# A change to a kernel

A Trainium2 kernel in Tile for eight cores. Each change is traced through the code before it is run; then its result is given, and at the end why.

## The inputs

From the reference program:

~~~python
D_MODEL = 1024
BATCH = 1
SEQ = 2048
DEPTH = 1
MIX_WIDTH = D_MODEL
ATT_WIDTH = MIX_WIDTH // 2
POOL_WIDTH = MIX_WIDTH - ATT_WIDTH
HEAD_DIM = 64
N_Q_HEADS = ATT_WIDTH // HEAD_DIM
N_KV_HEADS = 2
Q_PER_KV = N_Q_HEADS // N_KV_HEADS
KV_WIDTH = N_KV_HEADS * HEAD_DIM
Q_BLOCK = 128
GRID_W = 64
AXIS_ROPE_DIM = HEAD_DIM // 2
ROPE_THETA = 10000.0
POOL_WINDOWS = (2, 4, 8, 16)
N_POOL_GROUPS = len(POOL_WINDOWS)
POOL_GROUP_DIM = POOL_WIDTH // N_POOL_GROUPS
IN_PROJ_WIDTH = ATT_WIDTH + 2 * KV_WIDTH + POOL_WIDTH
D_FF = 2816
CONV_W = 3
N_MOD = 6
EPS = 1e-6
kernel_name = "hybrid_gqa_pool_convffn_adaln_block"
_drawn_inputs = setup_float32
def setup_float32(seed: int = 0) -> dict:
    key = jax.random.key(0)
    ks = jax.random.split(key, 16)
    f32 = jnp.float32
    nrm = lambda k, shape, s: jax.random.normal(k, shape, f32) * s
    return {
        "x": nrm(ks[0], (BATCH, SEQ, D_MODEL), 1.0),
        "c": nrm(ks[1], (BATCH, D_MODEL), 1.0),
        "w_ada": nrm(ks[2], (DEPTH, D_MODEL, N_MOD * D_MODEL), 0.5 * D_MODEL ** -0.5),
        "b_ada": nrm(ks[3], (DEPTH, N_MOD * D_MODEL), 0.01),
        "norm1_g": 1.0 + nrm(ks[4], (DEPTH, D_MODEL), 0.02),
        "w_in": nrm(ks[5], (DEPTH, D_MODEL, IN_PROJ_WIDTH), D_MODEL ** -0.5),
        "q_norm_g": 1.0 + nrm(ks[6], (DEPTH, HEAD_DIM), 0.02),
        "k_norm_g": 1.0 + nrm(ks[7], (DEPTH, HEAD_DIM), 0.02),
        "w_pool": nrm(ks[8], (DEPTH, N_POOL_GROUPS, POOL_GROUP_DIM, POOL_GROUP_DIM), POOL_GROUP_DIM ** -0.5),
        "pool_scale": 1.0 + nrm(ks[9], (DEPTH, POOL_WIDTH), 0.1),
        "w_out": nrm(ks[10], (DEPTH, MIX_WIDTH, D_MODEL), MIX_WIDTH ** -0.5),
        "norm2_g": 1.0 + nrm(ks[11], (DEPTH, D_MODEL), 0.02),
        "w_up": nrm(ks[12], (DEPTH, D_MODEL, 2 * D_FF), D_MODEL ** -0.5),
        "conv_w": nrm(ks[13], (DEPTH, CONV_W, 2 * D_FF), CONV_W ** -0.5),
        "conv_b": nrm(ks[14], (DEPTH, 2 * D_FF), 0.01),
        "w_down": nrm(ks[15], (DEPTH, D_FF, D_MODEL), D_FF ** -0.5),
    }
def setup_float32(seed=0):
    import zlib
    import numpy as np
    out = dict(_drawn_inputs(seed))
    spreads = {}
    factors = {'b_ada': 5.252,
     'norm1_g': 8.0,
     'q_norm_g': 8.0,
     'k_norm_g': 8.0,
     'pool_scale': 2.97,
     'norm2_g': 8.0,
     'conv_b': 34.441}
    for name, (base, spread) in spreads.items():
        noise = np.random.default_rng([zlib.crc32(name.encode()), seed]).standard_normal(out[name].shape)
        drawn = base * np.exp(spread * noise) if base else spread * noise
        out[name] = __import__('jax').numpy.asarray(drawn.astype(out[name].dtype))
    for name, factor in factors.items():
        out[name] = (out[name] * factor).astype(out[name].dtype)
    return out
def setup_inputs():
    return {k: jnp.asarray(v).astype(jnp.bfloat16) for k, v in setup_float32(0).items()}
~~~

## The kernel

This version passes the check below. Parts that the changes do not touch are left out, as marked.

~~~python
import numpy as np
import concourse.bass as bass
from concourse import mybir
from concourse.libnrt import PhysicalAddress, get_dma_mask_from_physical, logical_to_physical_core_id
F32 = mybir.dt.float32
BF = mybir.dt.bfloat16
FH = mybir.dt.float16
ACT = mybir.ActivationFunctionType
ALU = mybir.AluOpType
AX = mybir.AxisListType
NC = 8
T = 2048
D = 1024
TL = T // NC
KC = D // 128
DFF = 2816
MF = DFF // 128
EPS = 1e-6
GRP = [list(range(NC))]
WINS = (2, 4, 8, 16)
MA = 16
WARM = 18
MSC = 128.0
MSC2 = float(np.array([MSC, MSC], np.float16).view(np.float32)[0])
def input_shard_spec():
    sh = ("core_a", "core_b", "hbm")
    return {"c": (None, sh), "w_ada": (None, sh, None)}
ORDER = list(range(0, 64)) + list(range(192, 256)) + list(range(64, 192))
def _table():
# ... lines 30 to 32 left out
    inv = (1.0 / (np.float32(10000.0) ** (np.arange(0, 32, 2, dtype=np.float32) / np.float32(32)))).astype(np.float32)
    ar, ac = row[:, None] * inv[None], col[:, None] * inv[None]
    cr, sr, cc, sc = np.cos(ar), np.sin(ar), np.cos(ac), np.sin(ac)
    rope = np.concatenate([cr, cr, cc, cc, -sr, sr, -sc, sc], axis=1).astype(np.float32)
    order = np.array(ORDER)
    tab = np.zeros((NC, 128, 384), np.float32)
# ... lines 39 to 57 left out
def kernel(tc, ins, outs):
# ... lines 59 to 62 left out
    band_d = nc.inline_tensor(bands, name="const_band")
    bandh_d = nc.inline_tensor(bands_h, name="const_band_h")
    sync_dep = mybir.DependencyInfo(mybir.DependencyClass.Sync, mybir.DependencyReason.DATA)
    def after(inst, prev):
        tc.add_manual_dep(inst.ins, prev.ins.name, sync_dep, reason="order of loads")
        return inst
    with (
        tc.sbuf_pool(name="c", bufs=1) as cp,
        tc.sbuf_pool(name="xw", bufs=1, reuse_waits="tile") as xp,
        tc.sbuf_pool(name="uw", bufs=1, reuse_waits="tile") as up_,
    ):
        pid = nc.sync.partition_id()
# ... lines 75 to 79 left out
        ep = ep_cm.__enter__()
        def banks(tag, n, bufs):
            return lambda name=tag, dt=F32: pp.tile([128, n * (512 if dt == F32 else 1024)], dt, name=name, tag=tag, bufs=bufs)
        psA, psB, psV, psT = banks("a", 2, 2), banks("b", 1, 2), banks("v", 1, 1), banks("t", 1, 1)
        mk = ep.tile([128, TL], FH, name="mk")
        mva = ep.tile([128, 2, 2, 65], BF, name="mva")
        KA = xp.tile([128, NC, 2, TL], FH, name="KA", offset=32768)
        VA = ep.tile([128, NC, 260], BF, name="VA")
        qA = [ep.tile([128, 4, 2, 128], FH, name=f"qA{t}") for t in range(2)]
        zt = [ep.tile([128, 128], FH, name=f"z{i}") for i in range(2)]
        hx = cp.tile([128, 10, 16], BF, name="hx")
        mhalf = cp.tile([128, 8], F32, name="mhalf")
        def constants():
            nc.vector.memset(mhalf[:], -0.5)
            nc.vector.memset(mva[:], 1.0)
            for t in range(2):
                nc.vector.memset(qA[t][64:128, :, 0, :], 0.0)
                nc.vector.memset(qA[t][0:64, :, 1, :], 0.0)
                nc.vector.memset(zt[t][:], 0.0)
                nc.vector.memset(hx[:, 9 * t, :], 0.0)
        x = ins["x"]
        one = cp.tile([128, 1], F32, name="one")
        nc.vector.memset(one[:], 1.0)
        warm = cp.tile([128, 1], F32, name="warm")
        nc.scalar.activation(warm[:], one[:], ACT.Exp)
        constants()
        c_sb = cp.tile([128, 1], BF, name="c_sb")
        nc.sync.dma_start(out=c_sb[:], in_=ins["c"][:, :].rearrange("o p -> p o"))
        wa = xp.tile([128, 6 * D], BF, name="wa", offset=0)
        nc.sync.dma_start(out=wa[:, 0 : 2 * D], in_=ins["w_ada"][0, :, 0 : 2 * D])
        xt = [cp.tile([128, D], BF, name=f"xt{i}") for i in range(2)]
        xh = cp.tile([16, D], BF, name="xh")
        tab = cp.tile([128, 384], F32, name="tab")
        base = nc.sync.snap(pid * TL)
        nc.sync.dma_start(out=xt[0][0:64, :], in_=x[0, bass.ds(base, 64), :])
        nc.sync.dma_start(out=xt[0][64:128, :], in_=x[0, bass.ds(base + 192, 64), :])
        nc.sync.dma_start(out=xt[1][:, :], in_=x[0, bass.ds(base + 64, 128), :])
        nc.scalar.dma_start(out=tab[:], in_=tab_d[bass.ds(nc.scalar.snap(pid_a * 128), 128), :])
        hl = nc.scalar.snap((pid_a * TL + (T - 8)) % T)
        hr = nc.scalar.snap((pid_a * TL + TL) % T)
        nc.scalar.dma_start(out=xh[0:8, :], in_=x[0, bass.ds(hl, 8), :])
        nc.scalar.dma_start(out=xh[8:16, :], in_=x[0, bass.ds(hr, 8), :])
        idf = tab[:, 0:128]
        rope = tab[:, 128:384].rearrange("p (t c) -> p t c", t=2)
        r1 = cp.tile([68, 128], BF, name="r1")
        r2 = cp.tile([128, 128], BF, name="r2")
        r3 = cp.tile([48, 128], BF, name="r3")
        gqk = cp.tile([128, 2, 64], BF, name="gqk")
        cwr = ins["conv_w"][0].flatten().rearrange("(a b) -> a b", b=128)
        rows = lambda a: a.rearrange("(a b) -> a b", b=128)
        nc.gpsimd.dma_start(out=r1[0:48, :], in_=rows(ins["b_ada"][0, :]))
        nc.gpsimd.dma_start(out=r1[48:56, :], in_=rows(ins["norm1_g"][0, :]))
        nc.gpsimd.dma_start(out=r1[56:64, :], in_=rows(ins["norm2_g"][0, :]))
        nc.gpsimd.dma_start(out=r1[64:68, :], in_=rows(ins["pool_scale"][0, :]))
        nc.gpsimd.dma_start(out=gqk[:, 1, :], in_=ins["k_norm_g"][0:1, :].to_broadcast([128, 64]))
        nc.gpsimd.dma_start(out=gqk[:, 0, :], in_=ins["q_norm_g"][0:1, :].to_broadcast([128, 64]))
        wi = xp.tile([128, KC, 1280], BF, name="wi", offset=12288)
        wiv = ins["w_in"][0].rearrange("(k p) n -> p k n", p=128)
        nc.sync.dma_start(out=wi[:, :, 512:768], in_=wiv[:, :, 512:768])
        ce = cp.tile([128, 1], F32, name="ce")
        nc.scalar.activation(ce[:], c_sb[:], ACT.Exp, scale=-1.0)
        nc.vector.tensor_scalar(ce[:], ce[:], 1e38, 1.0, ALU.min, ALU.add)
        cr = cp.tile([128, 1], F32, name="cr")
        nc.vector.reciprocal(cr[:], ce[:])
        ca = cp.tile([128, 1], FH, name="ca")
        nc.vector.tensor_mul(ca[:], c_sb[:], cr[:])
        nc.vector.memset(KA[64:128, :, 0, :].bitcast(F32), MSC2)
        nc.vector.memset(KA[0:64, :, 1, :].bitcast(F32), MSC2)
        idh = cp.tile([128, 128], FH, name="idh")
        nc.vector.tensor_copy(idh[:], idf)
        idb = cp.tile([128, 128], BF, name="idb")
        nc.vector.tensor_copy(idb[:], idf)
        sel = cp.tile([8, 8, 128], FH, name="sel")
        nc.gpsimd.tensor_copy(sel[:], idf[0:8, 0:8].unsqueeze(2).to_broadcast([8, 8, 128]))
        mods = cp.tile([128, 48], F32, name="mods")
        ptl = cp.tile([128, 48], F32, name="ptl")
        pta = [cp.tile([128, NC, 16], F32, name="pta0"), cp.tile([128, NC, 32], F32, name="pta1")]
        def ada_mm(i):
            lo, hi = ((0, 16), (16, 48))[i]
            ps = psV("ada")
            for t in range(lo, hi):
                nc.tensor.matmul(ps[:, t : t + 1], lhsT=wa[:, t * 128 : (t + 1) * 128], rhs=ca[:], start=True, stop=True)
            (nc.vector.tensor_copy if i == 0 else nc.scalar.copy)(ptl[:, lo:hi], ps[:, lo:hi])
        def ada_ag(i):
            lo, hi = ((0, 16), (16, 48))[i]
            with tc.collective(replica_groups=GRP, shared_outs=[pta[i][:]], sems=1) as cc:
                inc = cc.remote_dma_broadcast_einops(pta[i][:], ptl[:, lo:hi], remote_sem=cc.sems[0], repeat="R p f -> S p R f")
                trig = cc.last_trigger
                cc.wait_inc(cc.sems[0], inc, acquire=[pta[i][:]])
            return trig
        def ada_sum(i):
            lo, hi = ((0, 16), (16, 48))[i]
            nc.vector.tensor_reduce(mods[:, lo:hi], pta[i][:].rearrange("p r t -> p t r"), AX.X, ALU.add)
            nc.vector.tensor_add(mods[:, lo:hi], mods[:, lo:hi], cols[:, lo:hi])
        cols = cp.tile([128, 68], F32, name="cols")
        cwc = cp.tile([128, 176], F32, name="cwc")
        pst = psT("rt", BF)
        nc.tensor.transpose(pst[:, 0:68], r1[:, :], idb[0:68, 0:68])
        nc.vector.tensor_copy(cols[:], pst[:, 0:68])
        ada_mm(0)
        wps = psA("warm")
        for i in range(WARM):
            nc.tensor.matmul(wps[:, 0:256], lhsT=wa[:, 0:128], rhs=wa[:, 0:256], start=True, stop=True)
        trig = ada_ag(0)
        ada_sum(0)
        for o in (0, 256):
            after(nc.sync.dma_start(out=wi[:, :, o : o + 256], in_=wiv[:, :, o : o + 256]), trig)
        after(nc.sync.dma_start(out=wa[:, 2 * D : 6 * D], in_=ins["w_ada"][0, :, 2 * D : 6 * D]), trig)
        for o in (768, 1024):
            after(nc.sync.dma_start(out=wi[:, :, o : o + 256], in_=wiv[:, :, o : o + 256]), trig)
        band = up_.tile([128, 2, 4, TL], FH, name="band", offset=57344)
        bandh = up_.tile([16, 4, TL], FH, name="bandh", offset=61440)
        after(nc.sync.dma_start(out=band[:], in_=band_d[bass.ds(nc.sync.snap(pid * 128), 128), :].rearrange("p (t g q) -> p t g q", t=2, g=4)), trig)
        after(nc.sync.dma_start(out=bandh[:], in_=bandh_d[bass.ds(nc.sync.snap(pid * 16), 16), :].rearrange("p (g q) -> p g q", g=4)), trig)
        wpl = cp.tile([128, 4, 128], BF, name="wpl")
        after(nc.sync.dma_start(out=wpl[:], in_=ins["w_pool"][0].rearrange("g c d -> c g d")), trig)
        n1, n2 = cols[:, 48:56], cols[:, 56:64]
        psc, cvb = cols[:, 64:68], cwc[:, 132:176]
        a1 = cp.tile([128, 8], F32, name="a1")
        nc.vector.scalar_tensor_tensor(a1[:], mods[:, 8:16], 1.0, n1, ALU.add, ALU.mult)
        b1 = mods[:, 0:8]
        if True:
            def rstd_of(ms, name, w=1, parts=128):
                r = ep.tile([128, w], F32, name=name)
                nc.vector.tensor_scalar(r[0:parts], ms, EPS, None, ALU.add)
                nc.gpsimd.tensor_tensor(r[0:parts], r[0:parts], mhalf[0:parts, 0:w], ALU.pow)
                return r
            hT = up_.tile([128, KC, 272], FH, name="hT", offset=49152)
            psx = [psB(f"xT{i}", FH)[:].rearrange("p (k c) -> p k c", k=4) for i in range(2)]
            psh = psV("xTh", FH)
            xn0 = None
            for i, (xx, p) in enumerate(((xt[0], 128), (xt[1], 128), (xh, 16))):
                ms = ep.tile([128, 1], F32, name=f"ms{i}")
                sq = ep.tile([128, D], BF, name="sq", bufs=1, tag="sq")
                nc.scalar.activation(sq[0:p], xx[0:p, :], ACT.Square, scale=1.0 / 32, accum_out=ms[0:p])
                r = rstd_of(ms[0:p], f"n1_{i}", 1, p)
                xn = ep.tile([128, D], FH, name="xn", bufs=2 if i < 2 else 1, tag="xn" if i < 2 else "xnh")
                nc.vector.tensor_scalar(xn[0:p], xx[0:p, :], r[0:p], None, ALU.mult)
                xn0 = xn if i == 0 else xn0
                for k in range(KC):
                    o = psx[k // 4][:, k % 4, i * 128 : (i + 1) * 128] if i < 2 else psh[:, k * 128 : k * 128 + p]
                    nc.tensor.transpose(o, xn[0:p, k * 128 : (k + 1) * 128], idh[0:p, 0:p])
            hraw = ep.tile([128, KC, 16], F32, name="hraw")
            nc.vector.tensor_copy(hraw[:], psh[:].rearrange("p (k c) -> p k c", k=KC)[:, :, 0:16])
            wps = psA("warm")
            for i in range(12):
                nc.tensor.matmul(wps[:, 0:256], lhsT=idh[:], rhs=xn0[:, 0:256], start=True, stop=True)
            rg = cp.tile([128, 2, 2, 2, 64], F32, name="rg")
            gf = cp.tile([128, 2, 64], F32, name="gf")
            nc.gpsimd.tensor_copy(gf[:, 1, :], gqk[:, 1, :])
            nc.gpsimd.tensor_scalar(gf[:, 0, :], gqk[:, 0, :], 0.125, 0.0, ALU.mult, ALU.add)
            for z in (1, 0):
                for t in range(2):
                    nc.gpsimd.tensor_mul(rg[:, t, z, 0, :], rope[:, t, 0:64], gf[:, z, :])
                    sv = rope[:, t, 64:128].rearrange("p (a b i) -> p a b i", a=2, b=2)
                    gv = gf[:, z, :].rearrange("p (a b i) -> p a b i", a=2, b=2)
                    ov = rg[:, t, z, 1, :].rearrange("p (a b i) -> p a b i", a=2, b=2)
                    for b in range(2):
                        nc.gpsimd.tensor_mul(ov[:, :, b, :], sv[:, :, b, :], gv[:, :, 1 - b, :])
            def rope_of(ps, nh, t, z, t1, t2, eng=nc.vector):
                pv = ps.rearrange("p (h d) -> p h d", d=64)
                t1v = t1.rearrange("p (h d) -> p h d", d=64)
                eng.tensor_mul(t1v, pv, rg[:, t, z, 0, :].unsqueeze(1).to_broadcast([128, nh, 64]))
                p5 = ps.rearrange("p (h a b i) -> p h a b i", a=2, b=2, i=16)
                o5 = t2.rearrange("p (h a b i) -> p h a b i", a=2, b=2, i=16)
                s5 = rg[:, t, z, 1, :].rearrange("p (a b i) -> p a b i", a=2, b=2)
                for b in range(2):
                    eng.tensor_mul(
                        o5[:, :, :, b, :], p5[:, :, :, 1 - b, :],
                        s5[:, :, b, :].unsqueeze(1).to_broadcast([128, nh, 2, 16]),
                    )
                eng.tensor_add(t1, t1, t2)
            def mean_sq(ps, nh, name):
                sq = ep.tile([128, 512], F32, name="rsq", bufs=1, tag="rsq")
                nc.scalar.activation(sq[:, 0 : nh * 64], ps, ACT.Square, scale=0.125)
                ss = ep.tile([128, nh], F32, name=name)
                nc.vector.tensor_reduce(ss[:], sq[:, 0 : nh * 64].rearrange("p (h d) -> p h d", d=64), AX.X, ALU.add)
                return rstd_of(ss[:], name + "r", nh)
            qp = [ep.tile([128, 512], FH, name=f"qp{t}") for t in range(2)]
            kr = ep.tile([128, 2, 128], FH, name="kr")
            kt1 = ep.tile([128, 2, 128], F32, name="kt1")
            kt2 = ep.tile([128, 2, 128], F32, name="kt2")
            ksq = ep.tile([128, 2, 128], F32, name="ksq")
            kss = ep.tile([128, 4], F32, name="kss")
            def q_mm(t, ps, ks):
                for k in ks:
                    nc.tensor.matmul(ps, lhsT=hT[:, k, t * 128 : (t + 1) * 128], rhs=wi[:, k, 0:512], start=k == 0, stop=k == KC - 1)
            def q_rope(t, ps):
                r = mean_sq(ps, 8, f"q{t}")
                t1 = ep.tile([128, 512], F32, name="rt1", bufs=1, tag="rt1")
                t2 = ep.tile([128, 512], F32, name="rt2", bufs=1, tag="rt2")
                rope_of(ps, 8, t, 0, t1[:], t2[:])
                nc.vector.tensor_mul(
                    qp[t][:].rearrange("p (j g d) -> p j g d", g=2, d=64), t1[:].rearrange("p (g j d) -> p j g d", g=2, d=64),
                    r[:].rearrange("p (g j) -> p j g", g=2).unsqueeze(3).to_broadcast([128, 4, 2, 64]),
                )
            def q_rope_pool(t, ps):
                q = ep.tile([128, 512], F32, name="q_sb")
                nc.scalar.copy(q[:], ps)
                r = mean_sq(q[:], 8, f"q{t}")
                t1 = ep.tile([128, 512], F32, name="rt1", bufs=1, tag="rt1")
                t2 = ep.tile([128, 512], F32, name="rt2", bufs=1, tag="rt2")
                rope_of(q[:], 8, t, 0, t1[:], t2[:], nc.gpsimd)
                nc.gpsimd.tensor_mul(
                    qp[t][:].rearrange("p (j g d) -> p j g d", g=2, d=64), t1[:].rearrange("p (g j d) -> p j g d", g=2, d=64),
                    r[:].rearrange("p (g j) -> p j g", g=2).unsqueeze(3).to_broadcast([128, 4, 2, 64]),
                )
            def q_T(t):
                pt = psT("qT", FH)
                for j in range(4):
                    nc.tensor.transpose(pt[:, j * 128 : (j + 1) * 128], qp[t][:, j * 128 : (j + 1) * 128], idh[:])
                ptv = pt[:, 0:512].rearrange("p (j c) -> p j c", j=4)
                nc.vector.tensor_copy(qA[t][0:64, :, 0, :], ptv[0:64])
                nc.vector.tensor_copy(qA[t][64:128, :, 1, :], ptv[64:128])
            ut = [up_.tile([128, 512], FH, name=f"ut{i}", offset=53504 + i * 1024) for i in range(3)]
            pooled = up_.tile([128, 4, TL], BF, name="pooled", offset=63488)
            cat = ep.tile([128, 2, KC, 128], BF, name="cat")
            catT = [cat[:, t] for t in range(2)]
            def pool_in(t, ps, ks):
                p, c0 = (128, t * 128) if t < 2 else (16, 256)
                for k in ks:
                    nc.tensor.matmul(ps[0:p, 0:512], lhsT=hT[:, k, c0 : c0 + p], rhs=wi[:, k, 768:1280], start=k == 0, stop=k == KC - 1)
                if ks[-1] == KC - 1:
                    nc.scalar.copy(ut[t][0:p, :], ps[0:p, 0:512])
            def pool_sums(h):
                ps = (psV, psT)[h]("sums", F32)
                for i in range(2):
                    g = 2 * h + i
                    for t in range(3):
                        p = 128 if t < 2 else 16
                        rhs = band[:, t, g, :] if t < 2 else bandh[:, g, :]
                        nc.tensor.matmul(ps[:, i * 256 : (i + 1) * 256], lhsT=ut[t][0:p, g * 128 : (g + 1) * 128], rhs=rhs, start=t == 0, stop=t == 2)
                nc.scalar.copy(pooled[:, 2 * h : 2 * h + 2, :], ps[:].rearrange("p (g q) -> p g q", g=2))
            def pool_mix(h):
                ps = (psV, psT)[h]("pmix", F32)
                for i in range(2):
                    g = 2 * h + i
                    nc.tensor.matmul(ps[:, i * 256 : (i + 1) * 256], lhsT=wpl[:, g, :], rhs=pooled[:, g, :], start=True, stop=True)
                for i in range(2):
                    g = 2 * h + i
                    nc.scalar.mul(cat[:, :, 4 + g, :], ps[:, i * 256 : (i + 1) * 256].rearrange("p (t q) -> p t q", t=2), psc[:, g : g + 1])
            ht = ep.tile([128, KC, 16], F32, name="ht")
            def halo_h():
                nc.vector.tensor_mul(ht[:], hraw[:], a1[:].unsqueeze(2).to_broadcast([128, KC, 16]))
                nc.vector.tensor_add(hT[:, :, 256:272], ht[:], b1.unsqueeze(2).to_broadcast([128, KC, 16]))
            ORDERED = {mybir.EngineType.PE, mybir.EngineType.Activation, mybir.EngineType.DVE}
            ms_cm = tc.manual_schedule(engines=ORDERED)
            ms_cm.__enter__()
            for k in range(4):
                nc.vector.tensor_scalar(hT[:, k, 0:256], psx[0][:, k, :], a1[:, k : k + 1], b1[:, k : k + 1], ALU.mult, ALU.add)
                nc.scalar.activation(hT[:, k + 4, 0:256], psx[1][:, k, :], ACT.Identity, scale=a1[:, k + 4 : k + 5], bias=b1[:, k + 4 : k + 5])
            kvp = [psV("kv0"), psT("kv1")]
            for i, k in enumerate((0, 4, 1, 5, 2, 6, 3, 7)):
                for t in range(2):
                    nc.tensor.matmul(kvp[t][:, 0:256], lhsT=hT[:, k, t * 128 : (t + 1) * 128], rhs=wi[:, k, 512:768], start=i == 0, stop=i == KC - 1)
            q0 = psA("q0")[:, 0:512]
            q1 = psA("q1")[:, 0:512]
            q_mm(0, q0, range(8))
            halo_h()
            for t in range(2):
                nc.scalar.activation(ksq[:, t, :], kvp[t][:, 0:128], ACT.Square, scale=0.125)
            nc.vector.tensor_reduce(kss[:], ksq[:].rearrange("p t (h d) -> p (t h) d", d=64), AX.X, ALU.add)
            krs = rstd_of(kss[:], "kss_r", 4)
            for t in range(2):
                rope_of(kvp[t][:, 0:128], 2, t, 1, kt1[:, t, :], kt2[:, t, :])
            for t in range(2):
                nc.scalar.copy(mva[:, t, :, 0:64], kvp[t][:, 128:256].rearrange("p (g d) -> p g d", g=2))
            nc.vector.tensor_mul(
                kr[:].rearrange("p t (h d) -> p (t h) d", d=64), kt1[:].rearrange("p t (h d) -> p (t h) d", d=64),
                krs[:].unsqueeze(2).to_broadcast([128, 4, 64]),
            )
            q_mm(1, q1, range(2))
            pt = psT("kT", FH)
            for t in range(2):
                nc.tensor.transpose(pt[:, t * 128 : (t + 1) * 128], kr[:, t, :], idh[:])
            nc.scalar.copy(mk[:], pt[:, 0:256])
            cc_cm = tc.collective(replica_groups=GRP, shared_outs=[KA[:], VA[:], pta[1][:]], sems=3)
            cc = cc_cm.__enter__()
            i1 = cc.remote_dma_broadcast_einops(KA[0:64, :, 0, :], mk[0:64, :], remote_sem=cc.sems[0], repeat="R p f -> S p R f")
            i1 += cc.remote_dma_broadcast_einops(KA[64:128, :, 1, :], mk[64:128, :], remote_sem=cc.sems[0], repeat="R p f -> S p R f")
            i2 = cc.remote_dma_broadcast_einops(VA[:], mva[:].rearrange("p t g d -> p (t g d)"), remote_sem=cc.sems[1], repeat="R p f -> S p R f")
            q_mm(1, q1, range(2, 8))
            q_rope(0, q0)
            ada_mm(1)
            i3 = cc.remote_dma_broadcast_einops(pta[1][:], ptl[:, 16:48], remote_sem=cc.sems[2], repeat="R p f -> S p R f")
            trig = cc.last_trigger
            q_rope_pool(1, q1)
            u0, u1 = psB("u0"), psB("u1")
            pool_in(0, u0, range(5))
            q_T(0)
            pool_in(0, u0, range(5, 8))
            pool_in(1, u1, range(8))
            cc.wait_inc(cc.sems[0], i1, acquire=[KA[:]])
            cc.wait_inc(cc.sems[1], i2, acquire=[VA[:]])
            cc.wait_inc(cc.sems[2], i3, acquire=[pta[1][:]])
            cc_cm.__exit__(None, None, None)
            chain = [trig] * 3
            def load(o, i):
                d = after(nc.sync.dma_start(out=o, in_=i), chain[-3])
                chain.append(d)
            att = [ep.tile([128, 8, 64], BF, name=f"att{t}") for t in range(2)]
            units = [(t, j) for t in range(2) for j in range(4)]
            mxs = {}
            def scores(c):
                u, ch = divmod(c, 4)
                t, j = units[u]
                if ch == 0:
                    mxs[u] = ep.tile([128, 4, 2], F32, name="mx", bufs=2, tag="mx")
                ps = psA("s")[:].rearrange("p (g n) -> p g n", g=2)
                for g in range(2):
                    p = slice(64 * g, 64 * g + 64)
                    nc.tensor.matmul(ps[:, 1 - g, :], lhsT=qA[t][p, j, g, :], rhs=KA[p, 2 * ch : 2 * ch + 2, g, :], start=True, stop=True)
                nc.vector.tensor_reduce(mxs[u][:, ch, :], ps, AX.X, ALU.max)
            def row_max(u):
                m2 = ep.tile([128, 2], F32, name="m2", bufs=2, tag="m2")
                nc.vector.tensor_reduce(m2[:], mxs[u][:].rearrange("p c g -> p g c"), AX.X, ALU.max)
                nc.vector.tensor_scalar(zt[u % 2][:].rearrange("p (a b) -> p a b", a=2)[:, :, 0], m2[:], -1.0 / MSC, None, ALU.mult)
            def max_rows(u):
                t, j = units[u]
                pz = psT("zT", FH)
                nc.tensor.transpose(pz[:, 0:128], zt[u % 2][:], idh[:])
                nc.scalar.copy(qA[t][64:128, j, 0, :], pz[64:128, 0:128])
                nc.scalar.copy(qA[t][0:64, j, 1, :], pz[0:64, 0:128])
            def probs(u, kp):
# ... lines 404 to 411 left out
                pe = ep.tile([128, 512], BF, name="pe", tag="pe", bufs=7)
                nc.scalar.activation(pe[:], st[:], ACT.Exp)
                return pe
            def values(kp, pe, pv):
                for i in range(4):
                    kk, g = i // 2, i % 2
                    nc.tensor.matmul(
                        pv[:, g * 65 : g * 65 + 65], lhsT=pe[:, i * 128 : (i + 1) * 128],
                        rhs=VA[:, kp, kk * 130 + g * 65 : kk * 130 + g * 65 + 65],
                        start=kp == 0 and i == 0, stop=kp == 7 and i >= 2, skip_group_check=True,
                    )
            def normalise(u, pv):
                t, j = units[u]
                pvv = pv[:, 0:130].rearrange("p (g d) -> p g d", g=2)
                rs = ep.tile([128, 2], F32, name="rs", bufs=2, tag="rs")
                nc.vector.reciprocal(rs[:], pvv[:, :, 64])
                nc.vector.tensor_mul(
                    att[t][:].rearrange("p (g j) d -> p g j d", g=2)[:, :, j, :], pvv[:, :, 0:64],
                    rs[:].unsqueeze(2).to_broadcast([128, 2, 64]),
                )
            def conv_cols():
                pc = psT("ct", BF)
                nc.tensor.transpose(pc[:, 0:128], r2[:, :], idb[:])
                nc.tensor.transpose(pc[:, 128:176], r3[:, :], idb[0:48, 0:48])
                nc.scalar.copy(cwc[:], pc[:, 0:176])
            a2 = ep.tile([128, 8], F32, name="a2")
            b2 = mods[:, 24:32]
            gb = [ep.tile([128, D], FH, name="g1bc"), cp.tile([128, D], FH, name="g2bc")]
            g1b, g2b = gb
            gc = [ep.tile([128, 8], FH, name=f"gc{i}") for i in range(2)]
            gr = ep.tile([8, 2, 128], FH, name="gr")
            def gates():
                nc.vector.scalar_tensor_tensor(a2[:], mods[:, 32:40], 1.0, n2, ALU.add, ALU.mult)
                for i, o in ((0, 16), (1, 40)):
                    nc.vector.tensor_copy(gc[i][:], mods[:, o : o + 8])
            def gates_T():
                pg = psT("gT", FH)
                for i in range(2):
                    nc.tensor.transpose(pg[0:8, i * 128 : (i + 1) * 128], gc[i][:], idh[:])
                nc.scalar.copy(gr[:], pg[0:8, 0:256].rearrange("p (i c) -> p i c", i=2))
            def gate_bc(i, n):
                ps = psT("gbc", F32)
                for k in range(4):
                    nc.tensor.matmul(ps[:, k * 128 : (k + 1) * 128], lhsT=sel[:, n * 4 + k, :], rhs=gr[:, i, :], start=True, stop=True)
                nc.scalar.copy(gb[i][:, n * 512 : (n + 1) * 512], ps[:])
            x1 = [cp.tile([128, D], FH, name=f"x1_{t}") for t in range(2)]
            h2T = cp.tile([128, KC, 258], BF, name="h2T")
            hm = ep.tile([128, 16], BF, name="hm")
            def att_cols(t, ks):
                af = att[t][:].rearrange("p h d -> p (h d)")
                pt = psT("attT", BF)
                for i, k in enumerate(ks):
                    nc.tensor.transpose(pt[:, i * 128 : (i + 1) * 128], af[:, k * 128 : (k + 1) * 128], idb[:])
                nc.scalar.copy(catT[t][:, ks[0] : ks[-1] + 1 : ks[1] - ks[0], :], pt[:, 0 : len(ks) * 128].rearrange("p (k c) -> p k c", c=128))
            def mix_part(t, n, ps, ks, last):
                for k in ks:
                    nc.tensor.matmul(ps, lhsT=catT[t][:, k, :], rhs=wo[:, k, n * 512 : (n + 1) * 512], start=t == 0 and k == 4, stop=last and k == ks[-1])
            def fold_gate(n):
                for k in (4, 5, 6, 7, 0, 1, 2, 3):
                    w = wo[:, k, n * 512 : (n + 1) * 512]
                    nc.gpsimd.tensor_mul(w, w, g1b[:, n * 512 : (n + 1) * 512])
            def mix_x(t, n, ps):
                nc.tensor.matmul(ps, lhsT=idb[:], rhs=xt[t][:, n * 512 : (n + 1) * 512], start=True, stop=False)
            def squares(t, n, ps):
                if n == 0:
                    n2r[t] = ep.tile([128, 2], F32, name=f"s2_{t}")
                sq = ep.tile([128, 512], BF, name="sq2", bufs=2, tag="sq2")
                nc.scalar.activation(sq[:], ps, ACT.Square, scale=1.0 / 32, accum_out=n2r[t][:, n : n + 1])
            def add_x(n, ps):
                sl = slice(n * 512, (n + 1) * 512)
                nc.vector.tensor_add(x1[0][:, sl], ps, xt[0][:, sl])
            def copy_x1(t, n, ps):
                (nc.scalar.copy if t and n else nc.vector.tensor_copy)(x1[t][:, n * 512 : (n + 1) * 512], ps)
            n2r = {}
            dgs = {}
            def norm2_rstd(t, between=None):
                ss = n2r[t]
                s1 = ep.tile([128, 1], F32, name=f"s3_{t}")
                nc.vector.tensor_add(s1[:], ss[:, 0:1], ss[:, 1:2])
                r = rstd_of(s1[:], f"n2_{t}")
                if between:
                    between()
                dgs[t] = ep.tile([128, 128], FH, name=f"dg{t}")
                nc.vector.tensor_scalar(dgs[t][:], idh[:], r[:], None, ALU.mult)
            def norm2_T(t, h, ps):
                for i in range(4):
                    k = 4 * h + i
                    nc.tensor.matmul(ps[:, i * 128 : (i + 1) * 128], lhsT=x1[t][:, k * 128 : (k + 1) * 128], rhs=dgs[t][:], start=True, stop=True)
                n2r[t, h] = ps
            def norm2_out(t, ks):
                for k in ks:
                    s = n2r[t, k // 4][:, k % 4 * 128 : k % 4 * 128 + 128]
                    if t == 0:
                        o = h2T[:, k, 1:257].rearrange("p (a b) -> p a b", b=64)[:, 0:4:3, :]
                        nc.vector.tensor_scalar(o, s.rearrange("p (a b) -> p a b", b=64), a2[:, k : k + 1], b2[:, k : k + 1], ALU.mult, ALU.add)
                    elif k >= 4:
                        nc.scalar.activation(h2T[:, k, 65:193], s, ACT.Identity, scale=a2[:, k : k + 1], bias=b2[:, k : k + 1])
                    else:
                        nc.vector.tensor_scalar(h2T[:, k, 65:193], s, a2[:, k : k + 1], b2[:, k : k + 1], ALU.mult, ALU.add)
            def halo():
                nc.vector.tensor_copy(hm[:, 0:8], h2T[:, :, 1])
                nc.vector.tensor_copy(hm[:, 8:16], h2T[:, :, 256])
                with tc.collective(replica_groups=GRP, shared_outs=[hx[:]], sems=1) as cc:
                    inc = cc.remote_dma_broadcast_einops(hx[:, 1:9, :], hm[:], remote_sem=cc.sems[0], repeat="R p f -> S p R f")
                    cc.wait_inc(cc.sems[0], inc, acquire=[hx[:]])
            def halo_in():
                nc.gpsimd.tensor_copy(h2T[:, :, 0], hx[:, bass.ds(pid_p, 1), 8:16].rearrange("p o k -> p (o k)"))
                nc.gpsimd.tensor_copy(h2T[:, :, 257], hx[:, bass.ds(pid_p + 2, 1), 0:8].rearrange("p o k -> p (o k)"))
            mix = {}
            plan = {}
            def at(slot, f, *args):
                plan.setdefault(slot, []).append((f, args))
            def mix_start(t, n):
                if t == 0:
                    mix[t, n] = psT("mix", F32)[:]
                else:
                    mix[t, n] = psA("mix")[:, 0:512]
# ... lines 529 to 538 left out
            for n in range(2):
                at(38 + 8 * n, mix_start, 0, n)
                for i, ks in enumerate(((4, 5), (6, 7), (0, 1), (2, 3))):
                    at(38 + 8 * n + i, lambda n, ks, i: mix_part(0, n, mix[0, n], ks, i == 3), n, ks, i)
                at(42 + 8 * n, lambda n: add_x(n, mix[0, n]), n)
                at(43 + 8 * n, lambda n: squares(0, n, x1[0][:, n * 512 : (n + 1) * 512]), n)
            at(51, att_cols, 1, (0, 2))
            at(52, norm2_rstd, 0)
            for h in range(2):
                at(54 + 2 * h, lambda h: norm2_T(0, h, psT("h2T")), h)
                for i in range(2):
                    at(54 + 2 * h + i, norm2_out, 0, (4 * h + 2 * i, 4 * h + 2 * i + 1))
            at(58, halo)
            at(59, halo_in)
            for n in range(2):
                at(52 + n, mix_start, 1, n)
                at(52 + n, lambda n: mix_x(1, n, mix[1, n]), n)
                for i, ks in enumerate(((4, 5), (6, 7), (0, 2))):
                    at(54 + 2 * i + n, lambda n, ks: mix_part(1, n, mix[1, n], ks, False), n, ks)
            if True:
                scores(0)
                scores(1)
                u2 = psB("u2")
                pool_in(2, u2, range(4))
                scores(2)
                pool_in(2, u2, range(4, 8))
                scores(3)
                pool_sums(0)
                load(r2[:, :], cwr[0:128, :])
                load(r3[0:4, :], cwr[128:132, :])
                load(r3[4:48, :], rows(ins["conv_b"][0, :]))
                wo = cp.tile([128, KC, D], BF, name="wo")
                wov = ins["w_out"][0].rearrange("(k p) n -> p k n", p=128)
                for k in range(0, KC, 2):
                    load(wo[:, k : k + 2, :], wov[:, k : k + 2, :])
                wuv = ins["w_up"][0].rearrange("(k p) (z n) -> p k z n", p=128, z=2)
                wua = [up_.tile([128, KC, 2, 256], BF, name=f"wua{i}", offset=i * 8192) for i in range(MA // 2)]
                for i in range(MA // 2):
                    for z in range(2):
                        load(wua[i][:, :, z, :], wuv[:, :, z, i * 256 : (i + 1) * 256])
                wdv = ins["w_down"][0].rearrange("(k p) n -> p k n", p=128)
                wd0 = xp.tile([128, 16, D], BF, name="wd0", offset=0)
                for k in range(0, 16, 4):
                    load(wd0[:, k : k + 4, :], wdv[:, k : k + 4, :])
                row_max(0)
                scores(4)
# ... lines 585 to 590 left out
                def pv_step(s2):
                    u2, kp2 = divmod(s2, 8)
                    if kp2 == 0:
                        pvs[u2] = psV("pv")
                    values(kp2, pes.pop(s2), pvs[u2])
# ... lines 596 to 632 left out
        with tc.sbuf_pool(name="late", bufs=1, reuse_waits="tile") as lp, tc.psum_pool(name="ps2", bufs=1, reuse_waits="tile") as p2:
            wub = lp.tile([128, KC, 2, (MF - MA) * 128], BF, name="wub")
            for z in range(2):
                nc.sync.dma_start(out=wub[:, :, z, :], in_=wuv[:, :, z, MA * 128 :])
            wd1 = xp.tile([128, 6, D], BF, name="wd1", offset=32768)
# ... lines 638 to 640 left out
            aT = lp.tile([128, MF, TL], BF, name="aT")
            turn = [2]
            def bank(name):
                turn[0] += 1
                return p2.tile([128, 512], F32, name=name, offset=(turn[0] - 1) % 8 * 2048)
            for m in range(MF):
                pss = [bank("u") for _ in range(2)]
                res = []
                for z, f in enumerate((m, MF + m)):
# ... lines 650 to 653 left out
                    t0 = lp.tile([128, TL], F32, name="t0", tag="t0", bufs=2)
# ... lines 655 to 657 left out
                    t2 = lp.tile([128, TL], F32 if z == 0 else BF, name="t2", tag=f"t2{z}", bufs=3)
                    nc.vector.scalar_tensor_tensor(t2[:], ps[:, 2:258], cw(2), t0[:], ALU.mult, ALU.add)
                    res.append(t2)
                sg = lp.tile([128, TL], BF, name="sg", tag="sg", bufs=3)
# ... lines 662 to 665 left out
            evs = [up_.tile([128, NC, w], BF, name=f"ev{i}", offset=i * 8192) for i, (t, c0, w) in enumerate(pieces)]
            ov = out[0].rearrange("(r s) d -> s r d", s=TL)
            with tc.collective(replica_groups=GRP, shared_outs=[e[:] for e in evs], sems=len(pieces)) as cc:
                for i, (t, c0, w) in enumerate(pieces):
# ... lines 670 to 673 left out
                    to = lp.tile([128, 512], F32, name="to", bufs=2, tag="to")
                    nc.vector.tensor_mul(to[:, 0:w], ps[:, 0:w], g2b[:, sl])
                    ob = lp.tile([128, w], BF, name=f"ob{i}")
                    nc.vector.tensor_add(ob[:], to[:, 0:w], x1[t][:, sl])
                    ev = evs[i]
                    for arm in tc.SwitchCoreId([mybir.EngineType.Pool, mybir.EngineType.SP], n=128):
# ... lines 680 to 687 left out
                        else:
# ... lines 689 to 691 left out
                            )
                            cc.wait_entry_barrier(synchronizes=[ev[:]])
                            cc.wait_inc(cc.sems[i], inc, acquire=[ev[:]])
                            sp = ((0, 64, 0), (64, 128, 192)) if t == 0 else ((0, 128, 64),)
                            for p0, p1, s0 in sp:
# ... lines 697 to 699 left out
~~~

## The check

Each version is built for the chip and then run in the instruction-level simulator with its race detector on. The run must end, and the outputs must be finite and agree with the reference within bounds. A version can fail by a data race, a semaphore race, a deadlock, NaN or inf, wrong values, a read of memory that it has not written, or a refusal by the build. The simulator fills memory that was never written with NaN and refuses most reads of bytes that still belong to an earlier tile. Tile gives a tile its slot at its first write; tiles of one tag take their slots in the order in which the code first writes them, while other ready work may be reordered; a deadlock over slots is found when the kernel is built.

## Change 1, to the kernel above

~~~diff
--- before.py
+++ after.py
@@ -19,7 +19,7 @@
 GRP = [list(range(NC))]
 WINS = (2, 4, 8, 16)
 MA = 16
-WARM = 18
+WARM = 14
 MSC = 128.0
 MSC2 = float(np.array([MSC, MSC], np.float16).view(np.float32)[0])
 def input_shard_spec():
@@ -97,6 +97,9 @@
                 nc.vector.memset(qA[t][0:64, :, 1, :], 0.0)
                 nc.vector.memset(zt[t][:], 0.0)
                 nc.vector.memset(hx[:, 9 * t, :], 0.0)
+        ORDERED = {mybir.EngineType.PE, mybir.EngineType.Activation, mybir.EngineType.DVE, mybir.EngineType.Pool}
+        ms_cm = tc.manual_schedule(engines=ORDERED)
+        ms_cm.__enter__()
         x = ins["x"]
         one = cp.tile([128, 1], F32, name="one")
         nc.vector.memset(one[:], 1.0)
@@ -135,7 +138,6 @@
         nc.gpsimd.dma_start(out=gqk[:, 0, :], in_=ins["q_norm_g"][0:1, :].to_broadcast([128, 64]))
         wi = xp.tile([128, KC, 1280], BF, name="wi", offset=12288)
         wiv = ins["w_in"][0].rearrange("(k p) n -> p k n", p=128)
-        nc.sync.dma_start(out=wi[:, :, 512:768], in_=wiv[:, :, 512:768])
         ce = cp.tile([128, 1], F32, name="ce")
         nc.scalar.activation(ce[:], c_sb[:], ACT.Exp, scale=-1.0)
         nc.vector.tensor_scalar(ce[:], ce[:], 1e38, 1.0, ALU.min, ALU.add)
@@ -143,14 +145,6 @@
         nc.vector.reciprocal(cr[:], ce[:])
         ca = cp.tile([128, 1], FH, name="ca")
         nc.vector.tensor_mul(ca[:], c_sb[:], cr[:])
-        nc.vector.memset(KA[64:128, :, 0, :].bitcast(F32), MSC2)
-        nc.vector.memset(KA[0:64, :, 1, :].bitcast(F32), MSC2)
-        idh = cp.tile([128, 128], FH, name="idh")
-        nc.vector.tensor_copy(idh[:], idf)
-        idb = cp.tile([128, 128], BF, name="idb")
-        nc.vector.tensor_copy(idb[:], idf)
-        sel = cp.tile([8, 8, 128], FH, name="sel")
-        nc.gpsimd.tensor_copy(sel[:], idf[0:8, 0:8].unsqueeze(2).to_broadcast([8, 8, 128]))
         mods = cp.tile([128, 48], F32, name="mods")
         ptl = cp.tile([128, 48], F32, name="ptl")
         pta = [cp.tile([128, NC, 16], F32, name="pta0"), cp.tile([128, NC, 32], F32, name="pta1")]
@@ -159,44 +153,47 @@
             ps = psV("ada")
             for t in range(lo, hi):
                 nc.tensor.matmul(ps[:, t : t + 1], lhsT=wa[:, t * 128 : (t + 1) * 128], rhs=ca[:], start=True, stop=True)
-            (nc.vector.tensor_copy if i == 0 else nc.scalar.copy)(ptl[:, lo:hi], ps[:, lo:hi])
+            nc.scalar.copy(ptl[:, lo:hi], ps[:, lo:hi])
         def ada_ag(i):
             lo, hi = ((0, 16), (16, 48))[i]
-            with tc.collective(replica_groups=GRP, shared_outs=[pta[i][:]], sems=1) as cc:
-                inc = cc.remote_dma_broadcast_einops(pta[i][:], ptl[:, lo:hi], remote_sem=cc.sems[0], repeat="R p f -> S p R f")
-                trig = cc.last_trigger
-                cc.wait_inc(cc.sems[0], inc, acquire=[pta[i][:]])
-            return trig
+            cm = tc.collective(replica_groups=GRP, shared_outs=[pta[i][:]], sems=1)
+            cc = cm.__enter__()
+            inc = cc.remote_dma_broadcast_einops(pta[i][:], ptl[:, lo:hi], remote_sem=cc.sems[0], repeat="R p f -> S p R f")
+            trig = cc.last_trigger
+            cc.wait_inc(cc.sems[0], inc, acquire=[pta[i][:]])
+            return cm, trig
         def ada_sum(i):
             lo, hi = ((0, 16), (16, 48))[i]
             nc.vector.tensor_reduce(mods[:, lo:hi], pta[i][:].rearrange("p r t -> p t r"), AX.X, ALU.add)
             nc.vector.tensor_add(mods[:, lo:hi], mods[:, lo:hi], cols[:, lo:hi])
         cols = cp.tile([128, 68], F32, name="cols")
         cwc = cp.tile([128, 176], F32, name="cwc")
-        pst = psT("rt", BF)
-        nc.tensor.transpose(pst[:, 0:68], r1[:, :], idb[0:68, 0:68])
-        nc.vector.tensor_copy(cols[:], pst[:, 0:68])
         ada_mm(0)
-        wps = psA("warm")
-        for i in range(WARM):
-            nc.tensor.matmul(wps[:, 0:256], lhsT=wa[:, 0:128], rhs=wa[:, 0:256], start=True, stop=True)
-        trig = ada_ag(0)
-        ada_sum(0)
-        for o in (0, 256):
+        cc_cm, trig = ada_ag(0)
+        for o in (512, 0, 256):
             after(nc.sync.dma_start(out=wi[:, :, o : o + 256], in_=wiv[:, :, o : o + 256]), trig)
         after(nc.sync.dma_start(out=wa[:, 2 * D : 6 * D], in_=ins["w_ada"][0, :, 2 * D : 6 * D]), trig)
         for o in (768, 1024):
             after(nc.sync.dma_start(out=wi[:, :, o : o + 256], in_=wiv[:, :, o : o + 256]), trig)
+        nc.vector.memset(KA[64:128, :, 0, :].bitcast(F32), MSC2)
+        nc.vector.memset(KA[0:64, :, 1, :].bitcast(F32), MSC2)
+        idh = cp.tile([128, 128], FH, name="idh")
+        nc.vector.tensor_copy(idh[:], idf)
+        idb = cp.tile([128, 128], BF, name="idb")
+        nc.vector.tensor_copy(idb[:], idf)
+        sel = cp.tile([8, 8, 128], FH, name="sel")
+        wps = psA("warm")
+        for i in range(WARM):
+            nc.tensor.matmul(wps[:, 0:256], lhsT=wa[:, 0:128], rhs=wa[:, 0:256], start=True, stop=True)
+        pst = psT("rt", BF)
+        nc.tensor.transpose(pst[:, 0:68], r1[:, :], idb[0:68, 0:68])
+        nc.vector.tensor_copy(cols[:], pst[:, 0:68])
         band = up_.tile([128, 2, 4, TL], FH, name="band", offset=57344)
         bandh = up_.tile([16, 4, TL], FH, name="bandh", offset=61440)
-        after(nc.sync.dma_start(out=band[:], in_=band_d[bass.ds(nc.sync.snap(pid * 128), 128), :].rearrange("p (t g q) -> p t g q", t=2, g=4)), trig)
-        after(nc.sync.dma_start(out=bandh[:], in_=bandh_d[bass.ds(nc.sync.snap(pid * 16), 16), :].rearrange("p (g q) -> p g q", g=4)), trig)
         wpl = cp.tile([128, 4, 128], BF, name="wpl")
-        after(nc.sync.dma_start(out=wpl[:], in_=ins["w_pool"][0].rearrange("g c d -> c g d")), trig)
         n1, n2 = cols[:, 48:56], cols[:, 56:64]
         psc, cvb = cols[:, 64:68], cwc[:, 132:176]
         a1 = cp.tile([128, 8], F32, name="a1")
-        nc.vector.scalar_tensor_tensor(a1[:], mods[:, 8:16], 1.0, n1, ALU.add, ALU.mult)
         b1 = mods[:, 0:8]
         if True:
             def rstd_of(ms, name, w=1, parts=128):
@@ -206,23 +203,23 @@
                 return r
             hT = up_.tile([128, KC, 272], FH, name="hT", offset=49152)
             psx = [psB(f"xT{i}", FH)[:].rearrange("p (k c) -> p k c", k=4) for i in range(2)]
-            psh = psV("xTh", FH)
-            xn0 = None
-            for i, (xx, p) in enumerate(((xt[0], 128), (xt[1], 128), (xh, 16))):
+            def norm1(i, xx, p):
                 ms = ep.tile([128, 1], F32, name=f"ms{i}")
                 sq = ep.tile([128, D], BF, name="sq", bufs=1, tag="sq")
                 nc.scalar.activation(sq[0:p], xx[0:p, :], ACT.Square, scale=1.0 / 32, accum_out=ms[0:p])
-                r = rstd_of(ms[0:p], f"n1_{i}", 1, p)
+                return rstd_of(ms[0:p], f"n1_{i}", 1, p)
+            def norm1_T(i, xx, p, r, out_of):
                 xn = ep.tile([128, D], FH, name="xn", bufs=2 if i < 2 else 1, tag="xn" if i < 2 else "xnh")
                 nc.vector.tensor_scalar(xn[0:p], xx[0:p, :], r[0:p], None, ALU.mult)
-                xn0 = xn if i == 0 else xn0
                 for k in range(KC):
-                    o = psx[k // 4][:, k % 4, i * 128 : (i + 1) * 128] if i < 2 else psh[:, k * 128 : k * 128 + p]
-                    nc.tensor.transpose(o, xn[0:p, k * 128 : (k + 1) * 128], idh[0:p, 0:p])
-            hraw = ep.tile([128, KC, 16], F32, name="hraw")
-            nc.vector.tensor_copy(hraw[:], psh[:].rearrange("p (k c) -> p k c", k=KC)[:, :, 0:16])
+                    nc.tensor.transpose(out_of(k), xn[0:p, k * 128 : (k + 1) * 128], idh[0:p, 0:p])
+                return xn
+            for i in range(2):
+                r = norm1(i, xt[i], 128)
+                xn0 = norm1_T(i, xt[i], 128, r, lambda k: psx[k // 4][:, k % 4, i * 128 : (i + 1) * 128])
+            cc_cm.__exit__(None, None, None)
             wps = psA("warm")
-            for i in range(12):
+            for i in range(8):
                 nc.tensor.matmul(wps[:, 0:256], lhsT=idh[:], rhs=xn0[:, 0:256], start=True, stop=True)
             rg = cp.tile([128, 2, 2, 2, 64], F32, name="rg")
             gf = cp.tile([128, 2, 64], F32, name="gf")
@@ -250,10 +247,10 @@
                     )
                 eng.tensor_add(t1, t1, t2)
             def mean_sq(ps, nh, name):
-                sq = ep.tile([128, 512], F32, name="rsq", bufs=1, tag="rsq")
-                nc.scalar.activation(sq[:, 0 : nh * 64], ps, ACT.Square, scale=0.125)
+                if ps is not None:
+                    nc.scalar.activation(rsq[:, 0 : nh * 64], ps, ACT.Square, scale=0.125)
                 ss = ep.tile([128, nh], F32, name=name)
-                nc.vector.tensor_reduce(ss[:], sq[:, 0 : nh * 64].rearrange("p (h d) -> p h d", d=64), AX.X, ALU.add)
+                nc.vector.tensor_reduce(ss[:], rsq[:, 0 : nh * 64].rearrange("p (h d) -> p h d", d=64), AX.X, ALU.add)
                 return rstd_of(ss[:], name + "r", nh)
             qp = [ep.tile([128, 512], FH, name=f"qp{t}") for t in range(2)]
             kr = ep.tile([128, 2, 128], FH, name="kr")
@@ -261,11 +258,12 @@
             kt2 = ep.tile([128, 2, 128], F32, name="kt2")
             ksq = ep.tile([128, 2, 128], F32, name="ksq")
             kss = ep.tile([128, 4], F32, name="kss")
+            rsq = ep.tile([128, 512], F32, name="rsq")
             def q_mm(t, ps, ks):
                 for k in ks:
                     nc.tensor.matmul(ps, lhsT=hT[:, k, t * 128 : (t + 1) * 128], rhs=wi[:, k, 0:512], start=k == 0, stop=k == KC - 1)
             def q_rope(t, ps):
-                r = mean_sq(ps, 8, f"q{t}")
+                r = mean_sq(None, 8, f"q{t}")
                 t1 = ep.tile([128, 512], F32, name="rt1", bufs=1, tag="rt1")
                 t2 = ep.tile([128, 512], F32, name="rt2", bufs=1, tag="rt2")
                 rope_of(ps, 8, t, 0, t1[:], t2[:])
@@ -322,9 +320,9 @@
             def halo_h():
                 nc.vector.tensor_mul(ht[:], hraw[:], a1[:].unsqueeze(2).to_broadcast([128, KC, 16]))
                 nc.vector.tensor_add(hT[:, :, 256:272], ht[:], b1.unsqueeze(2).to_broadcast([128, KC, 16]))
-            ORDERED = {mybir.EngineType.PE, mybir.EngineType.Activation, mybir.EngineType.DVE}
-            ms_cm = tc.manual_schedule(engines=ORDERED)
-            ms_cm.__enter__()
+            rh = norm1(2, xh, 16)
+            ada_sum(0)
+            nc.vector.scalar_tensor_tensor(a1[:], mods[:, 8:16], 1.0, n1, ALU.add, ALU.mult)
             for k in range(4):
                 nc.vector.tensor_scalar(hT[:, k, 0:256], psx[0][:, k, :], a1[:, k : k + 1], b1[:, k : k + 1], ALU.mult, ALU.add)
                 nc.scalar.activation(hT[:, k + 4, 0:256], psx[1][:, k, :], ACT.Identity, scale=a1[:, k + 4 : k + 5], bias=b1[:, k + 4 : k + 5])
@@ -334,8 +332,11 @@
                     nc.tensor.matmul(kvp[t][:, 0:256], lhsT=hT[:, k, t * 128 : (t + 1) * 128], rhs=wi[:, k, 512:768], start=i == 0, stop=i == KC - 1)
             q0 = psA("q0")[:, 0:512]
             q1 = psA("q1")[:, 0:512]
+            psh = psB("xTh", FH)
+            norm1_T(2, xh, 16, rh, lambda k: psh[:, k * 128 : k * 128 + 16])
             q_mm(0, q0, range(8))
-            halo_h()
+            cc_cm = tc.collective(replica_groups=GRP, shared_outs=[KA[:], VA[:], pta[1][:]], sems=3)
+            cc = cc_cm.__enter__()
             for t in range(2):
                 nc.scalar.activation(ksq[:, t, :], kvp[t][:, 0:128], ACT.Square, scale=0.125)
             nc.vector.tensor_reduce(kss[:], ksq[:].rearrange("p t (h d) -> p (t h) d", d=64), AX.X, ALU.add)
@@ -348,27 +349,29 @@
                 kr[:].rearrange("p t (h d) -> p (t h) d", d=64), kt1[:].rearrange("p t (h d) -> p (t h) d", d=64),
                 krs[:].unsqueeze(2).to_broadcast([128, 4, 64]),
             )
-            q_mm(1, q1, range(2))
+            q_mm(1, q1, range(4))
+            nc.scalar.activation(rsq[:], q0, ACT.Square, scale=0.125)
             pt = psT("kT", FH)
             for t in range(2):
                 nc.tensor.transpose(pt[:, t * 128 : (t + 1) * 128], kr[:, t, :], idh[:])
             nc.scalar.copy(mk[:], pt[:, 0:256])
-            cc_cm = tc.collective(replica_groups=GRP, shared_outs=[KA[:], VA[:], pta[1][:]], sems=3)
-            cc = cc_cm.__enter__()
             i1 = cc.remote_dma_broadcast_einops(KA[0:64, :, 0, :], mk[0:64, :], remote_sem=cc.sems[0], repeat="R p f -> S p R f")
             i1 += cc.remote_dma_broadcast_einops(KA[64:128, :, 1, :], mk[64:128, :], remote_sem=cc.sems[0], repeat="R p f -> S p R f")
             i2 = cc.remote_dma_broadcast_einops(VA[:], mva[:].rearrange("p t g d -> p (t g d)"), remote_sem=cc.sems[1], repeat="R p f -> S p R f")
-            q_mm(1, q1, range(2, 8))
+            q_mm(1, q1, range(4, 8))
             q_rope(0, q0)
             ada_mm(1)
             i3 = cc.remote_dma_broadcast_einops(pta[1][:], ptl[:, 16:48], remote_sem=cc.sems[2], repeat="R p f -> S p R f")
             trig = cc.last_trigger
-            q_rope_pool(1, q1)
+            hraw = ep.tile([128, KC, 16], F32, name="hraw")
+            nc.vector.tensor_copy(hraw[:], psh[:].rearrange("p (k c) -> p k c", k=KC)[:, :, 0:16])
             u0, u1 = psB("u0"), psB("u1")
             pool_in(0, u0, range(5))
             q_T(0)
             pool_in(0, u0, range(5, 8))
-            pool_in(1, u1, range(8))
+            halo_h()
+            q_rope_pool(1, q1)
+            nc.gpsimd.tensor_copy(sel[:], idf[0:8, 0:8].unsqueeze(2).to_broadcast([8, 8, 128]))
             cc.wait_inc(cc.sems[0], i1, acquire=[KA[:]])
             cc.wait_inc(cc.sems[1], i2, acquire=[VA[:]])
             cc.wait_inc(cc.sems[2], i3, acquire=[pta[1][:]])
@@ -556,8 +559,13 @@
                 for i, ks in enumerate(((4, 5), (6, 7), (0, 2))):
                     at(54 + 2 * i + n, lambda n, ks: mix_part(1, n, mix[1, n], ks, False), n, ks)
             if True:
+                load(band[:], band_d[bass.ds(nc.sync.snap(pid * 128), 128), :].rearrange("p (t g q) -> p t g q", t=2, g=4))
+                load(bandh[:], bandh_d[bass.ds(nc.sync.snap(pid * 16), 16), :].rearrange("p (g q) -> p g q", g=4))
+                load(wpl[:], ins["w_pool"][0].rearrange("g c d -> c g d"))
                 scores(0)
+                pool_in(1, u1, range(4))
                 scores(1)
+                pool_in(1, u1, range(4, 8))
                 u2 = psB("u2")
                 pool_in(2, u2, range(4))
                 scores(2)
~~~

### Trace

1. Hunks, in order.
 - `WARM` goes from 18 to 14.
 - `manual_schedule` opens just after the definition of `constants()`, and its set gains Pool.
 - The `wi` 512:768 load leaves the head.
 - KA memsets, `idh`, `idb`, `sel` leave the head.
 - `ada_mm` copies `ptl` on ScalarE in both cases. `ada_ag` returns its open context.
 - `ada_sum(0)`, warm matmuls, the `r1` transpose, `a1` move later. `band`, `bandh`, `wpl` loads leave.
 - norm1 is split; the halo rows leave the loop; the second warm loop has 8 trips.
 - `rsq` becomes one plain tile; `mean_sq` may skip its square.
 - The old `manual_schedule` entry becomes `norm1(2)`, `ada_sum(0)`, `a1`.
 - `psh` moves from tag "v" to tag "b"; collective 2 opens earlier; q1 splits 4+4.
 - `hraw`, `halo_h`, `q_rope_pool`, `sel` move; `pool_in(1)` moves between score steps; three loads become `load` calls.

2. Warm loops. In these two loops `wps` takes a "a" buffer and nothing reads it. `rhs=wa[:, 0:256]` was loaded by the first `wa` DMA (0:2D); `xn0` is now the i=1 tile, written by `norm1_T` before. Fewer trips change timing only.

3. New names before first use. `idh` and `idb` are copied from `idf` (`tab`, loaded on the ScalarE queue) ahead of the `rt` transpose and of `norm1_T`. `cols` is written after that transpose, then read by `ada_sum(0)` and `n1`. `a1` is written by `scalar_tensor_tensor` ahead of the `hT` writes. `hraw` is assigned before `halo_h()` is called, so the closure finds it. `sel` is written by Pool before the attention part, ahead of any `gate_bc`. Each read has its writer earlier in the trace.

4. `wi` 512:768: does the K/V matmul read before the load? The loop `for o in (512, 0, 256)` writes it, the 768 and 1024 loads finish the columns, and Tile orders the matmul behind the write of the same tile. The five ranges cover 0..1280. Closed.

5. Tag "b", two buffers. First writes, in this order: psx0, psx1, `psh`, u0, u1, u2.
 - `psh` waits for the four VectorE reads of psx0 (`hT[:, k]`, k 0..3) or for the four ScalarE reads of psx1. Both stand before `norm1_T(2, ...)` in the trace and need `a1`, not `psh`.
 - u0 needs the reads of the other one, also earlier.
 - u1 needs the `hraw` copy. That copy precedes `pool_in(1, u1, range(4))` in the trace, and needs only the `psh` transposes, which are before `q_mm(0)` on TensorE.
 - u2 needs the `ut[0]` copy from `pool_in(0, u0, range(5, 8))`.
 Does any wait point forward in the trace? None does. `psh` offsets end at 7*128+16 = 912 of 1024 fp16 elements, inside one bank, and only the written 16 columns per block are read.

6. Tags "v" and "t". "v": ada(0), kv0, ada(1), then the later users. ada(0) is freed by the `ptl` copy; kv0 is freed by `ksq`, `rope_of` and the `mva` copies, all ahead of `ada_mm(1)`. "t": rt, kv1, kT, qT. kv1's last reads stand before the kT transposes. No later tile of either tag is needed to free an earlier one.

7. Tag "a": warm, warm, q0, q1, s(0), s(1). s(0) takes q0's buffer: readers are the new `rsq` square and `q_rope(0)`. s(1) takes q1's: the reader is the `nc.scalar.copy(q[:], ps)` in `q_rope_pool(1)`, traced before `scores(0)`. With `pool_in(1)` moved behind `scores(0)`, that copy has no tie to it: ScalarE reaches it after the `ut[0]` copy. It closes here.

8. `rsq`. The square of q0 writes all 512 columns; `mean_sq(None, 8, "q0")` reduces them on VectorE; then `q_rope_pool(1)` squares `q` into the same tile. That rewrite follows a VectorE read on another engine; Tile tracks the write-after-read on the tile and adds the semaphore. The q0 square is traced after `q_mm(0, q0, range(8))`, whose last matmul carries `stop`. The q1 group is 0..3 then 4..7: k=0 starts, k=7 stops. The Trainium skill on PSUM says a `first_mm` clears bits over its bank and quadrants; here ada(1) and kT use other banks, so q1's half sum survives.

9. Pool in program order: can it deadlock? Its list is the row DMAs, collective 1, two pows, `gf`/`rg`, the halo pow, the `krs` pow, the q0 pow, q1 work, `sel`, and later gates, norm2 pows and halo work, with whatever parts of the collectives run there. If the first wait sits on Pool, the norm1 pows stall until all eight cores send; each send needs `ada_mm(0)` and the ScalarE copy, neither behind a Pool pow. In collective 2 the sends need `mk` (after `krs`), `mva` and `ptl`; each is produced by work traced earlier. All four ordered engines follow one trace, and no dependency among them points later in it, so every core reaches its sends. No cycle appears.

10. Collective contexts. Context 1 exits before context 2 enters. `pta[0]` is read by `ada_sum(0)` after the wait with `acquire=[pta[i][:]]` and after the exit. Could a peer write KA before this core's memset? Context 2 names `KA[:]` in `shared_outs` and opens after both memsets in the trace; they also write other halves than the broadcasts do (`KA[64:128, :, 0]` against `KA[64:128, :, 1]`). VA and `pta[1]` have no local writer. `mk` and `mva` are sources, written before their sends. The three waits keep their own semaphores and counts.

11. Late loads. `band` sits at 57344..61440, `bandh` to 63488, `pooled` to 65536. Each of `band` and `bandh` is now written in `load`, before `pool_sums(0)` reads it; `wua[7]`, covering 57344..65536, is loaded after these in the trace and waits for their readers. `hT` ends at 53504, so `wua[6]` waits for `pool_in(2)`, which is before it. `chain[-3]` always points backwards, so the SP queue holds no forward wait. `wpl` is read by `pool_mix`, whose call is in the omitted lines; its load is traced before `scores(0)`.

12. `pool_in(1)` and `pool_in(2)`. Both `pool_in(1)` pieces run k 0..3 and 4..7; the second ends at 7, so `ut[1]` is copied before `pool_sums(0)`. `pool_in(2)` reads `hT[:, k, 256:272]`, written by `halo_h()` ahead of it. The stationary columns and the values are the former ones.

13. Operands. The ScalarE copy of `ptl` reads fp32 PSUM and writes SBUF; the `hraw` copy reads fp16 from PSUM on VectorE, and the skill's PSUM page allows reads of any dtype at element alignment. `sel` on Pool touches SBUF only. Space does not grow materially: `rsq` keeps its 2 KiB. The scheduling exit and some plan slots lie in omitted lines and are not judged.

14. Weighing. No fault was found, certain or possible. The riskiest new access is `psh` in tag "b" between psx0 and u1; the `hraw` copy before `pool_in(1, u1, range(4))` frees it in order. Next is Pool under fixed order around the collectives, where step 9 finds only backward dependencies. The forecast is a pass, with the remaining doubt on how collectives behave under an ordered Pool.

Verdict before the run: it passes the check (chance of passing: 77 in 100).

### Result

The version passed the check.

## Why change 1 passed

A near version read memory that it had not written, or went out of bounds:

~~~text
concourse.bass_interp.WorkerFailure: Worker process crashed during simulation: 1 (exit code 1), 2 (exit code 1), 3 (exit code 1), 4 (exit code 1), 5 (exit code 1), 6 (exit code 1), 7 (exit code 1), 8 (exit code 1)
Worker 1 raised RuntimeError: Attempt to read data for sbuf tensor band_233 (id: 41) accessed memory that's uninitialized
(The other workers' errors are in this exception's `raised`, and on stderr.)
~~~

From that version to this one:

~~~diff
--- before.py
+++ after.py
@@ -560,4 +560,7 @@
                     at(54 + 2 * i + n, lambda n, ks: mix_part(1, n, mix[1, n], ks, False), n, ks)
             if True:
+                load(band[:], band_d[bass.ds(nc.sync.snap(pid * 128), 128), :].rearrange("p (t g q) -> p t g q", t=2, g=4))
+                load(bandh[:], bandh_d[bass.ds(nc.sync.snap(pid * 16), 16), :].rearrange("p (g q) -> p g q", g=4))
+                load(wpl[:], ins["w_pool"][0].rearrange("g c d -> c g d"))
                 scores(0)
                 pool_in(1, u1, range(4))
@@ -570,7 +573,4 @@
                 scores(3)
                 pool_sums(0)
-                load(band[:], band_d[bass.ds(nc.sync.snap(pid * 128), 128), :].rearrange("p (t g q) -> p t g q", t=2, g=4))
-                load(bandh[:], bandh_d[bass.ds(nc.sync.snap(pid * 16), 16), :].rearrange("p (g q) -> p g q", g=4))
-                load(wpl[:], ins["w_pool"][0].rearrange("g c d -> c g d"))
                 load(r2[:, :], cwr[0:128, :])
                 load(r3[0:4, :], cwr[128:132, :])
~~~

The near version breaks at the move of the `band`, `bandh` and `wpl` loads. The change deletes them from the head, where they ran `after(..., trig)`, and puts them back as `load(band[:], ...)` and its two neighbours just ahead of `scores(0)`. The only printed matmuls that read `band[:, t, g, :]` and `bandh[:, g, :]` are in `pool_sums`, first called as `pool_sums(0)` after `scores(3)`.

The near version differs only in where those three `load` lines stand: behind `pool_sums(0)`. Its run stopped with `Attempt to read data for sbuf tensor band_233 (id: 41) accessed memory that's uninitialized`, and the tensor named is the one `pool_sums(0)` uses as `rhs`. Tile derives a read-after-write from the order in which instructions are traced, so a load traced after the matmul cannot be that matmul's producer. The message and the two orders together pin this rule. Traced first, the same load becomes the writer the matmul waits for, whenever its DMA lands. In the kernel before change 1 the loads stood at the head, ahead of every such read as well.

`bandh` has the same order and was saved by the same lines; a failure on it is not run, because `band` is met first.

On a chip. No chip run of this version is shown, and a pass in the simulator leaves that open.

The trace in hindsight. The forecast was right. Step 11 decided it: `band` and `bandh` are written "before `pool_sums(0)` reads it", which is the point the near version breaks.

Two steps contain false words. Step 9's "the norm1 pows stall until all eight cores send" describes something that does not happen by default: `cc.wait_inc` executes nothing and holds no engine; later accesses of the `acquire=` buffers wait. Step 11's "so the SP queue holds no forward wait" goes too far. `chain[-3]` does point backwards, but the loads of `wua[6]` and `wua[7]` take the bytes of `ut`, `band` and `pooled`, and no call of `pool_sums(1)` or `pool_mix` is printed before those loads, so they also wait for readers traced after them. Step 14's ranking of `psh` as the riskiest access is a judgement that neither run tests.

The `wpl` reader in step 11 rested on left-out lines, as the step says. The result settles the doubt about collectives under an ordered Pool, for the simulator.

To carry over. When a change moves a load nearer to its use in Tile, check that the load is still traced before the first instruction that reads the buffer, including reads inside helper functions such as `pool_sums`, at the point where they are called.
